# A change to a kernel

A Trainium2 kernel in Tile. Each change is traced through the code before it is run; then its result is given, and at the end why.

## The inputs

From the reference program:

~~~python
D_MODEL = 1024
BATCH = 1
SEQ = 512
DEPTH = 1
DEC_BATCH = 1
DEC_SEQ = 32
PAST_LEN = 1024
CHUNK = 64
Q_BLOCK = 128
DIFF_HEADS = 4
HEAD_DIM = 64
DIFF_WIDTH = DIFF_HEADS * 2 * HEAD_DIM
GMLP_GROUPS = 4
GMLP_CHUNK = 128
GMLP_GROUP_DIM = 128
GMLP_WIDTH = GMLP_GROUPS * GMLP_GROUP_DIM
MIX_WIDTH = DIFF_WIDTH + GMLP_WIDTH
IN_COLS = 3 * DIFF_WIDTH + 2 * GMLP_WIDTH
D_FF = 2816
N_MEM = 256
MEM_HEADS = 4
MEM_HEAD_DIM = D_MODEL // MEM_HEADS
LN_EPS = 1e-5
ALPHA = (2 * DEPTH) ** 0.25
BETA = (8 * DEPTH) ** -0.25
kernel_name = "hybrid_diffattn_gmlp_macaron_deepnorm_stream_step"
F32 = jnp.float32
_first_inputs = setup_inputs
_narrow_inputs = setup_inputs
~~~

The reference program's inputs, by name, type and shape:

~~~text
x_prompt: float32 [1, 512, 1024]
x_sample: float32 [1, 32, 1024]
cache_k: float32 [1, 1, 1024, 4, 2, 64]
cache_v: float32 [1, 1, 1024, 4, 128]
cache_mem_k: float32 [1, 1, 256, 4, 256]
cache_mem_v: float32 [1, 1, 256, 4, 256]
mem_prompt: float32 [1, 256, 1024]
ffn1_w_gu: float32 [1, 1024, 5632]
ffn1_w_down: float32 [1, 2816, 1024]
ln1_g: float32 [1, 1024]
ln1_b: float32 [1, 1024]
w_in: float32 [1, 1024, 2560]
lambda_q1: float32 [1, 64]
lambda_k1: float32 [1, 64]
lambda_q2: float32 [1, 64]
lambda_k2: float32 [1, 64]
subln_g: float32 [1, 128]
gmlp_ln_g: float32 [1, 512]
gmlp_ln_b: float32 [1, 512]
gmlp_ws: float32 [1, 4, 128, 128]
gmlp_bs: float32 [1, 4, 128]
w_out: float32 [1, 1024, 1024]
ln2_g: float32 [1, 1024]
ln2_b: float32 [1, 1024]
cross_wq: float32 [1, 1024, 1024]
cross_wk: float32 [1, 1024, 1024]
cross_wv: float32 [1, 1024, 1024]
cross_wo: float32 [1, 1024, 1024]
ln3_g: float32 [1, 1024]
ln3_b: float32 [1, 1024]
ffn2_w_gu: float32 [1, 1024, 5632]
ffn2_w_down: float32 [1, 2816, 1024]
ln4_g: float32 [1, 1024]
ln4_b: float32 [1, 1024]
~~~

## The kernel

This version passes the check below. Parts that the changes do not touch are left out, as marked.

~~~python
import itertools
import math
from contextlib import ExitStack
import concourse.bass as bass
import concourse.tile as tile
from concourse import mybir
from concourse.masks import make_identity
from concourse._compat import with_exitstack
F32 = mybir.dt.float32
F32R = mybir.dt.float32r
I32 = mybir.dt.int32
AF = mybir.ActivationFunctionType
ALU = mybir.AluOpType
AX = mybir.AxisListType
P = 128
D_MODEL = 1024
NK = 8
NP_TOK = 512
NS_TOK = 32
T = NP_TOK + NS_TOK
# ... lines 21 to 27 stand in the diff
NMEM = 256
ALPHA = 2.0 ** 0.25
LAM_INIT = 0.2
F32_MAX = 3.4e38
EPS = 1e-5
SLOPES = [2.0 ** (-2 * (h + 1)) for h in range(HEADS)]
# ... lines 34 to 39 stand in the diff
    "ck": (1, 2),
    "cmk": (1,),
    "cmv": (0, 1),
    "cv": (3,),
    "gv": (0, 1),
# ... lines 45 to 55 left out
GM_TAG = "scp"
SAMPLE_TAGS = ('pt', 'scp', 'acc', 'po')
ATT_TAG = "pt"
WOUT_K = (1, 4, 5, 7, 6, 0, 3, 2)
MID_ORDER = (
    "a0 a0 a0 a0 a0 a1 a0 a1 q2 a0 a0 a1 a0 a1 a1 a0 k2 a1 s0 a1 a1 a1 v1 a2 a1 q3 k3 a2 a2 a2 u1 a2 a2 "
    "a2 a2 w0 a3 a3 a2 a3 g1 x1 a3 a2 a3 a3 a3 n u0 a3 a3 s1 x0 u2 u3 m1 m3 m0 a3 m4 w1 x3 m2 y2 y1 x2 y0 "
# ... lines 63 to 72 left out
CROSS_ORDER = (
    "k4 k0 c0 c3 c2 c1 d3 d0 d2 d1 v1 k3 k5 k1 q6 k7 s0 k2 q4 s1 q7 k6 v0 s2 s7 q5 s3 o7 s4 s5 o2 t o0 o4 "
    "o1 o3 o5 s6 o6 p"
).split()
CROSS_WEIGHTS = {"t": (("cmk", 0), ("cmk", 1)), "p": (("cmv", 0), ("cmv", 1))}
for _i in range(8):
    CROSS_WEIGHTS[f"k{_i}"] = (("wk", _i),)
# ... lines 80 to 101 stand in the diff
    for step in MID_ORDER:
        order.extend(MID_WEIGHTS.get(step, ()))
    folded([("wout", m) for m in range(NK)])
    order.extend(("mem", i) for i in range(2))
    for step in CROSS_ORDER:
        order.extend(CROSS_WEIGHTS.get(step, ()))
    folded([("wo", m) for m in range(NK)])
# ... lines 109 to 115 stand in the diff
def layer_kernel(ctx, tc, d):
    nc = tc.nc
    V, S, G, PE, DMA = nc.vector, nc.scalar, nc.gpsimd, nc.tensor, nc.sync
    cnt = [0]
    def nm(s):
        cnt[0] += 1
        return f"{s}_{cnt[0]}"
    gp = ctx.enter_context(tc.tile_pool(name="gp", bufs=1))
    wp = ctx.enter_context(tc.tile_pool(name="wp", bufs=1))
    acc_pool = ctx.enter_context(tc.tile_pool(name="accp", bufs=2, space=bass.MemoryType.PSUM))
    aux_pool = ctx.enter_context(tc.tile_pool(name="auxp", bufs=2, space=bass.MemoryType.PSUM))
    def acc():
        return acc_pool.tile([P, 2, 512], F32, tag="acc", name=nm("acc"))
    def aux(tag):
        return aux_pool.tile([P, 512], F32, tag=tag, name=nm(tag), bufs=1)
    def scp():
        return aux_pool.tile([P, 512], F32, tag="scp", name=nm("scp"))
    def t1(dt=F32):
        return gp.tile([P, HALF], dt, tag="t1", name=nm("t1"), bufs=3)
    def lnt(tag, bufs, dt=F32):
        return gp.tile([P, HALF], dt, tag=tag, name=nm(tag), bufs=bufs)
    def tiny(w=8, dt=F32, tag="tiny"):
        return gp.tile([P, w], dt, tag=tag, name=nm(tag), bufs=16)
    order = stream_order()
    offs, o = {}, 0
    for e in order:
        if e not in offs:
            offs[e] = o
            o += P * stream_size(e)
    raws, split = {}, {}
    state = {"raw": 0, "split": 0, "next": 0}
    def pool_if(key):
        return G if key in POOL_W else V
    def copy_if(key, out, in_):
        if key in POOL_W:
            S.activation(out, in_, AF.Copy)
        else:
            V.tensor_copy(out, in_)
    def on_pool(i):
        return order[i] in POOL_W
    def parts(i, n):
        return [slice(0, FIRST), slice(FIRST, n)] if i == 0 else [slice(0, n)]
    def emit_raw(upto):
        while state["raw"] < min(upto, len(order)):
# ... lines 160 to 166 stand in the diff
            t = wp.tile([P, CH], F32, tag="raw", name=nm("raw"), bufs=3)
            for c in parts(i, n):
                state["dma"] = DMA.dma_start(out=t[:, c], in_=src[:, c])
                if i == 0 and c.start == 0:
                    DMA.dma_start(out=D[0], in_=d["xT"][0])
            raws[i] = t
            state["raw"] += 1
    def split_w(src, n, eng):
        hi = wp.tile([P, CH], F32R, tag="whi", name=nm("whi"), bufs=4)
        lo = wp.tile([P, CH], F32R, tag="wlo", name=nm("wlo"), bufs=4)
        S.activation(hi[:, :n], src, AF.Copy)
        eng.tensor_tensor(out=lo[:, :n], in0=src, in1=hi[:, :n].bitcast(F32), op=ALU.subtract)
# ... lines 179 to 204 stand in the diff
                "B": (self.s31, ("s3", "s1")),
# ... lines 206 to 221 stand in the diff
        def all(self):
            for f in ("sums", "A", "B", "C"):
                self.step(f)
            return self
# ... lines 226 to 231 stand in the diff
                mybir.DependencyInfo(mybir.DependencyClass.NoSync, mybir.DependencyReason.DATA), reason="turn",
            )
        turns[e] = last or ins
        return ins
    def emit_split(upto):
        while state["split"] < min(upto, len(order)):
            i = state["split"]
            emit_raw(i + 1)
            if by_seven(order[i]):
                emit_raw(i + 2)
                split[i] = Seven(raws.pop(i), raws.pop(i + 1))
                state["split"] += 2
                continue
            n = stream_size(order[i])
            raw = raws.pop(i)
            if order[i][0] == "mem":
                split[i] = (raw, None)
            else:
                hi = wp.tile([P, CH], F32R, tag="whi", name=nm("whi"), bufs=4)
                lo = wp.tile([P, CH], F32R, tag="wlo", name=nm("wlo"), bufs=4)
                eng = G if on_pool(i) else V
# ... lines 253 to 259 left out
    def chunks(key, n=1, ahead=1):
        i = state["next"]
        assert order[i][0] == key, (order[i], key)
        state["next"] = i + n
        emit_raw(i + n + 2)
        emit_split(i + n + ahead)
        return [split.pop(j) for j in range(i, i + n)]
# ... lines 267 to 280 left out
    def proj(ps, cols, ch, xh, xl, nk, ko=None):
        wh, wl = ch
        for i, k in enumerate(ko or range(nk)):
            ks = slice(k * P, (k + 1) * P)
            mm3(ps, cols, wh[:, ks], wl[:, ks], xh[k], xl[k], i == 0, i == nk - 1)
    def const(shape, dt=F32, name=None):
        return gp.tile(shape, dt, name=nm(name or "const"))
    lnp = const([P, 64], name="lnp")
    XH = [gp.tile([P, T], F32R, name=nm("xh")) for _ in range(NK)]
    XL = [gp.tile([P, T], F32R, name=nm("xl")) for _ in range(NK)]
    D = [gp.tile([P, T], F32, name=nm("res")) for _ in range(NK)]
    def split_x(k):
        S.activation(XH[k], D[k], AF.Copy)
        V.tensor_tensor(out=XL[k], in0=D[k], in1=XH[k].bitcast(F32), op=ALU.subtract)
    emit_raw(1)
    for k in range(1, NK):
        DMA.dma_start(out=D[k], in_=d["xT"][k])
# ... lines 298 to 300 left out
    DMA.dma_start(out=lnp, in_=d["lnp"])
# ... lines 302 to 311 left out
    V.tensor_scalar(out=gains, in0=gains, scalar1=-0.5, scalar2=None, op0=ALU.mult)
# ... lines 313 to 318 left out
        V.tensor_scalar(out=nv[:w, :n], in0=v[:w, :n], scalar1=-0.5, scalar2=None, op0=ALU.mult)
# ... lines 320 to 324 left out
        for _ in range(3):
# ... lines 326 to 335 left out
    class PostNorm:
        def __init__(self, idx, order, alpha=1.0, last=False):
            self.idx, self.order, self.alpha, self.last = idx, order, alpha, last
            self.shift, self.s, self.q = {}, {}, {}
            self.prev, self.count = {}, [0, 0]
        def add(self, m, hf, ps):
            a, b = HALVES[hf]
            n = b - a
            dm = D[m][:, a:b]
            i = self.count[hf]
            self.count[hf] += 1
            assert self.order[hf][i] == m
# ... lines 348 to 354 stand in the diff
                i_v = V.tensor_tensor(out=dm, in0=dm, in1=self.shift[hf], op=ALU.subtract)
                if i == NK - 2:
                    dn = D[self.order[hf][i + 1]][:, a:b]
                    V.scalar_tensor_tensor(
                        out=dn, in0=dn, scalar=self.alpha, in1=self.shift[hf], op0=ALU.mult, op1=ALU.subtract
                    )
            else:
                if hf == 1:
                    with tc.high_priority(offset=300):
                        self.m, self.v = aux("pt")[:, :n], aux("po")[:, :n]
# ... lines 365 to 371 stand in the diff
                self.prev[hf] = (dm, sq)
            elif i == NK - 1 and hf == 1:
                with tc.high_priority(offset=300):
                    PE.matmul(self.m, lhsT=ones1024, rhs=dm, start=False, stop=True)
# ... lines 376 to 382 stand in the diff
                G.tensor_tensor(out=self.s[hf], in0=s0, in1=dm, op=ALU.add)
                issued.append(G.tensor_tensor(out=self.q[hf], in0=q0, in1=sq, op=ALU.add))
                if i == NK - 1:
                    self.m, self.v = aux("pt")[:, :n], aux("po")[:, :n]
                    PE.matmul(self.m, lhsT=ones1024, rhs=self.s[hf], start=True, stop=True)
                    PE.matmul(self.v, lhsT=ones1024, rhs=self.q[hf], start=True, stop=True)
            return issued
        def finish(self, hf):
            a, b = HALVES[hf]
            on_pool = () if hf == 0 else POOL_LAST if self.last else POOL_LN
            mine = [m for m in self.order[hf] if m not in on_pool]
            early = mine[: 2 + hf]
            latest = []
            m2, f, r, ms = (lnt("ln", 4) for _ in range(4))
            def centre(m, eng=V, mean=self.m):
                dm = D[m][:, a:b]
                eng.tensor_tensor(out=dm, in0=dm, in1=mean, op=ALU.subtract)
# ... lines 400 to 463 left out
    def folded(keys):
        held = {}
        for hf, g in FOLDED:
            for j in range(4):
                m = 4 * g + j
                if (hf, g) != (1, 1):
                    held[m] = chunks(keys[m])[0]
                yield m, hf, held.pop(m) if hf else held[m]
            if (hf, g) == (0, 0):
                held.clear()
    def proj_into_norm(key, xh, xl, nk, ln, ko=None):
        todo, share = [], 0
        for i, (m, hf, ch) in enumerate(folded([key] * NK)):
            if i % 2 == 0:
                ps = acc()
            proj([ps[:, i % 2, :HALF]], [HALVES[hf]], ch, xh, xl, nk, ko)
            issued = ln.add(m, hf, ps[:, i % 2, :HALF])
            if ln.count[hf] == NK:
                todo = ln.finish(hf)
                share = -(-NK // (2 * NK - 1 - i)) if hf == 0 else NK
            with ExitStack() as es:
                if hf == 1:
                    for ins in issued:
                        es.enter_context(tc.issue_after(ins.ins))
                for f in todo[:share]:
                    f()
            todo = todo[share:]
    def both(ch, xh, xl, nk):
        ps = acc()
        proj([ps[:, 0, :HALF], ps[:, 1, :HALF]], HALVES, ch, xh, xl, nk)
        return ps[:, :, :HALF]
    def v3(t_):
# ... lines 496 to 519 stand in the diff
                        if f in ("t1", "t2"):
                            V.scalar_tensor_tensor(
                                out=t[f], in0=x0, scalar=-1.0, in1=x1, op0=ALU.mult, op1=ALU.subtract
# ... lines 523 to 583 stand in the diff
                turn(
                    V.scalar_tensor_tensor(
# ... lines 586 to 592 stand in the diff
                    turn(S.activation(ht[:, h1], s1, AF.Silu))
                    turn(
                        V.scalar_tensor_tensor(
# ... lines 596 to 649 stand in the diff
    base_s = mc.tile([P, 512], F32, name="base_s")
    base_n = mc.tile([P, NS_TOK], F32, name="base_n")
    gcol = mc.tile([P, 1], F32, name="gcol")
    cvec = mc.tile([P, 1], F32, name="cvec")
    comb = mc.tile([P, 64], F32, name="comb")
    grow = mc.tile([P, 512], F32, name="grow")
    brow = mc.tile([P, 512], F32, name="brow")
    bsr = mc.tile([P, 4, P], F32, name="bsr")
# ... lines 658 to 661 left out
    nlam = mc.tile([P, 1], F32, name="nlam")
    slope_s = [mc.tile([P, 1], F32, name=f"slope_s{pr}") for pr in range(2)]
    def mid_constants(temp):
        def neg_abs(dst, w, pats):
            ti = temp(I32)[:, :512]
            for p0, p1, b_ in pats:
                G.iota(ti[p0:p1, :w], pattern=[[-1, w]], base=b_, channel_multiplier=1)
            V.tensor_copy(dst, ti[:, :w])
            V.scalar_tensor_tensor(out=dst, in0=dst, scalar=-1.0, in1=dst, op0=ALU.mult, op1=ALU.min)
        neg_abs(base, 512, [(0, P, 384)])
        G.memset(base[0:64, 448:512], -1e30)
        neg_abs(base_s, 512, [(32 * j, 32 * j + 32, PAST) for j in range(4)])
        neg_abs(base_n, NS_TOK, [(32 * j, 32 * j + 32, 0) for j in range(4)])
        lam4 = temp(F32)[:, : 4 * HD]
        DMA.dma_start(out=lam4, in_=d["lam"].partition_broadcast(P))
        l2, le = tiny(), tiny()
        lw = t1()
# ... lines 679 to 687 left out
        V.tensor_tensor(out=nlam, in0=le[:, 1:2], in1=le[:, 0:1], op=ALU.subtract)
        V.tensor_scalar(out=nlam, in0=nlam, scalar1=-LAM_INIT, scalar2=None, op0=ALU.add)
        DMA.dma_start(out=gcol, in_=d["subln"])
        V.tensor_scalar(out=gcol, in0=gcol, scalar1=1.0 - LAM_INIT, scalar2=None, op0=ALU.mult)
        G.memset(cvec, 1.0)
        for j in (1, 3):
            G.tensor_copy(cvec[32 * j : 32 * j + 32], nlam[32 * j : 32 * j + 32])
        for pr in range(2):
            for j in range(2):
                G.memset(slope_s[pr][64 * j : 64 * j + 64], -SLOPES[2 * pr + j])
        idv = identF.rearrange("p (h m q) -> p h m q", h=2, m=2)
        V.tensor_tensor(
            out=comb.rearrange("p (h q) -> p h q", h=2), in0=idv[:, :, 0], in1=idv[:, :, 1], op=ALU.add
        )
        DMA.dma_start(out=grow, in_=d["glng"].partition_broadcast(P))
        V.tensor_scalar(out=grow, in0=grow, scalar1=0.5, scalar2=None, op0=ALU.mult)
        DMA.dma_start(out=brow, in_=d["glnb"].partition_broadcast(P))
        DMA.dma_start(out=bsr, in_=d["gbs"].partition_broadcast(P))
        wst = temp(F32)[:, :512]
        DMA.dma_start(out=wst, in_=d["gws"])
        for g in range(4):
            G.affine_select(
                out=wst[:, g * P : (g + 1) * P], in_=wst[:, g * P : (g + 1) * P],
                pattern=[[1, P]], compare_op=ALU.is_ge, fill=0.0, base=0, channel_multiplier=-1,
            )
        wsf = wst.rearrange("p (g t) -> p g t", g=4)
        S.activation(wsh, wsf, AF.Copy)
        V.tensor_tensor(out=wsl, in0=wsf, in1=wsh.bitcast(F32), op=ALU.subtract)
        DMA.dma_start(out=gcols, in_=d["glngc"])
        V.tensor_scalar(out=gcols, in0=gcols, scalar1=0.25, scalar2=None, op0=ALU.mult)
        DMA.dma_start(out=bcols, in_=d["glnbc"])
        V.tensor_scalar(out=bsr, in0=bsr, scalar1=0.5, scalar2=None, op0=ALU.mult)
        V.tensor_scalar(out=bcols, in0=bcols, scalar1=64.0, scalar2=None, op0=ALU.mult)
        sums = scp()
        for i, w_ in enumerate((wsh, wsl)):
            PE.matmul(sums, lhsT=ones128, rhs=w_.rearrange("p g t -> p (g t)"), start=i == 0, stop=i == 1)
        for g in range(4):
            V.scalar_tensor_tensor(
                out=bsr[:, g], in0=sums[:, g * P : (g + 1) * P], scalar=bcols[:, g : g + 1], in1=bsr[:, g],
                op0=ALU.mult, op1=ALU.add,
            )
    ffn("ffn1", PostNorm(0, FOLDED_ORDER), False, mid_constants)
    with tc.tile_pool(name="mid", bufs=1) as mp:
        def mt(tag, bufs, w=512, dt=F32):
            return mp.tile([P, w], dt, tag=tag, name=nm(tag), bufs=bufs)
        def psum(tag):
            return acc()[:, 0] if tag == "acc" else scp() if tag == "scp" else aux(tag)
        O = [mp.tile([P, T], F32, name=nm("o")) for _ in range(HEADS)]
        M = mp.tile([P, 4, T], F32, name="M")
        GT = mp.tile([P, 5, 512], F32, name="GT")
        QS = [[mp.tile([P, 2, P], F32R, name=nm("qs")) for _ in range(2)] for _ in range(2)]
        for pair in QS:
            for t_ in pair:
                G.memset(t_.bitcast(F32), 0.0)
# ... lines 742 to 752 left out
        def q_done(h, qk):
            hp = h % 2
# ... lines 755 to 769 left out
        def tok_major(ch, ps, tt):
            a, w = TOK_TILES[tt]
            for k in range(NK):
# ... lines 773 to 781 left out
                xh, xl = XH[k][:, a : a + w], XL[k][:, a : a + w]
# ... lines 783 to 906 left out
        def att_block(h, i, e, po):
            n = P * (i + 1)
            pt = psum(ATT_TAG)
            for kt in range(i + 1):
                ks = slice(kt * P, (kt + 1) * P)
# ... lines 912 to 915 left out
            for kt in range(i + 1):
                ks = slice(kt * P, (kt + 1) * P)
# ... lines 918 to 938 left out
        def attention(h):
            e = {0: att_weights(h, 0)}
            yield
            for i in range(4):
# ... lines 943 to 945 left out
                if i % 2 == 0:
                    po = aux("po").rearrange("p (b c) -> p b c", b=2)
# ... lines 948 to 953 left out
        def sample_scores(pr):
# ... lines 955 to 958 left out
            for c, n in enumerate(SW):
                sp = scp()
# ... lines 961 to 988 left out
            pt, pn = psum(SAMPLE_TAGS[0]), psum(SAMPLE_TAGS[1])
            for c, n in enumerate(SW):
# ... lines 991 to 994 left out
                for kt in range(n // w):
                    k0 = (4 * c + kt) * 64
                    dst = pt[:, k0 : k0 + 64] if c < 2 else pn[:NS_TOK, :64]
# ... lines 998 to 1004 left out
        def sample_pv(pr, tT):
            cv = chunks("cv", 2)
            po = psum(SAMPLE_TAGS[2])[:, :256]
# ... lines 1008 to 1040 left out
        def first_qk(hf):
            cs = slice(*HALVES[hf])
# ... lines 1043 to 1056 left out
        held = chunks("v", 2), chunks("gv", 2)
# ... lines 1058 to 1074 left out
        blocks = {h: attention(h) for h in range(HEADS)}
        weights = {}
        steps = {
# ... lines 1078 to 1090 left out
        for step in MID_ORDER:
# ... lines 1092 to 1097 left out
    with tc.tile_pool(name="cross", bufs=1) as cp:
        def t3(dt=F32):
            return cp.tile([P, 512], dt, tag="t3", name=nm("t3"), bufs=3)
        def ptile():
            return cp.tile([P, 512], F32R, tag="pt", name=nm("pt"), bufs=10)
        def qt():
            return cp.tile([P, T], F32R, tag="cq", name=nm("cq"), bufs=24)
        MTH, MTL = [], []
        mk_mem = chunks("mem", 2)
        for i in range(2):
            raw = mk_mem[i][0]
            for j in range(2):
                a, b = qt(), qt()
                src = raw[:, j * 512 : (j + 1) * 512]
# ... lines 1112 to 1128 left out
        def mem_values(c):
            chs = chunks("wv", 4)
            cs = slice(c * 512, (c + 1) * 512)
            for mt in range(2):
                ps = acc()[:, 0]
                for k in range(NK):
                    wh, wl = (t_[:, (k % 2) * 512 : (k % 2) * 512 + 512] for t_ in chs[k // 2])
                    xh, xl = (t_[k][:, mt * P : (mt + 1) * P] for t_ in (MTH, MTL))
# ... lines 1137 to 1153 left out
        done = []
        started = {}
        def q_half(m, hf):
# ... lines 1157 to 1159 left out
            cs = slice(*HALVES[hf])
# ... lines 1161 to 1167 left out
        def softmax_T(ps, n_maps):
# ... lines 1169 to 1179 left out
            pt = aux(("pt", "po")[len(done) % 2])
# ... lines 1181 to 1205 left out
        def cross_values(h, hf):
            pth, ptl = PT.pop((h, hf))
            po = acc()[:, 0]
# ... lines 1209 to 1217 left out
            for et in range(2):
                kk = 2 * h + et
                src = po[:, et * 256 : (et + 1) * 256]
                cs = slice(256 * hf, 256 * hf + 256)
# ... lines 1222 to 1242 left out
        def sample_cross_values():
# ... lines 1244 to 1260 left out
            po = ps[:, 0]
            for et in range(2):
                PE.transpose(po[:, 256 + et * P : 256 + (et + 1) * P], f[:, et * P : (et + 1) * P], identF)
            for kk in range(NK):
                a = 256 + (kk % 2) * P + (kk // 2) * NS_TOK
                src = po[:, a : a + NS_TOK]
# ... lines 1267 to 1269 left out
        steps = {
# ... lines 1271 to 1280 left out
        for step in CROSS_ORDER:
# ... lines 1282 to 1284 left out
def pack(inputs):
# ... lines 1286 to 1290 left out
    def mtile(w, c0):
        k = w.shape[0] // P
        return w[:, c0 : c0 + P].reshape(k, P, P).transpose(1, 0, 2).reshape(P, k * P)
    def ktile(w, c0, i):
        return w[2 * i * P : 2 * (i + 1) * P, c0 : c0 + 512].reshape(2, P, 512).transpose(1, 0, 2).reshape(P, CH)
    def rows4(w, i):
        return w[4 * i * P : 4 * (i + 1) * P].reshape(4, P, 256).transpose(1, 0, 2).reshape(P, CH)
    w_in = a("w_in")[0]
    gu = {"ffn1": a("ffn1_w_gu")[0], "ffn2": a("ffn2_w_gu")[0]}
    dn = {"ffn1": a("ffn1_w_down")[0], "ffn2": a("ffn2_w_down")[0]}
    sq = {"wout": a("w_out")[0], "wk": a("cross_wk")[0], "wq": a("cross_wq")[0], "wo": a("cross_wo")[0]}
    wv = a("cross_wv")[0]
    dff = dn["ffn1"].shape[0]
    ckT = a("cache_k")[0, 0].transpose(1, 2, 3, 0).reshape(HEADS, P, PAST)
    cv = a("cache_v")[0, 0]
    cmkT = a("cache_mem_k")[0, 0].reshape(NMEM, D_MODEL).T.reshape(NK, P, NMEM)
    cmv = a("cache_mem_v")[0, 0].reshape(NMEM, D_MODEL)
    memT = a("mem_prompt")[0].T.reshape(NK, P, NMEM)
    def block(e):
        k = e[0]
# ... lines 1311 to 1317 stand in the diff
        if k in ("v", "gv"):
            c0 = (1024 if k == "v" else 2048) + 256 * (e[1] // 2)
            return rows4(w_in[:, c0 : c0 + 256], e[1] % 2)
        if k in sq:
            return mtile(sq[k], e[1] * P)
        if k == "wv":
            return ktile(wv, 512 * (e[1] // 4), e[1] % 4)
        if k == "ck":
            return ckT[e[1]]
        if k == "cv":
            return rows4(cv[:, 2 * (e[1] // 2) : 2 * (e[1] // 2) + 2].reshape(PAST, 256), e[1] % 2)
        if k == "mem":
            return memT[4 * e[1] : 4 * e[1] + 4].transpose(1, 0, 2).reshape(P, CH)
        if k == "cmk":
            return cmkT[4 * e[1] : 4 * e[1] + 4].transpose(1, 0, 2).reshape(P, CH)
        if k == "cmv":
            return cmv[e[1] * P : (e[1] + 1) * P]
        raise KeyError(k)
    ws = np.concatenate([np.ascontiguousarray(block(e)).reshape(-1) for e in dict.fromkeys(stream_order())])
# ... lines 1337 to 1367 left out
    for name, shape in OUTS.items():
# ... lines 1369 to 1389 left out
~~~

## The check

Each version is built for the chip and then run in the instruction-level simulator with its race detector on. The run must end, and the outputs must be finite and agree with the reference within bounds. A version can fail by a data race, a semaphore race, a deadlock, NaN or inf, wrong values, a read of memory that it has not written, or a refusal by the build. The simulator fills memory that was never written with NaN and refuses most reads of bytes that still belong to an earlier tile. Tile gives a tile its slot at its first write; tiles of one tag take their slots in the order in which the code first writes them, while other ready work may be reordered; a deadlock over slots is found when the kernel is built.

## Change 1, to the kernel above

~~~diff
--- before.py
+++ after.py
@@ -21,7 +21,10 @@
 HALF = 272
 HALVES = ((0, HALF), (HALF, T))
 TOK_TILES = ((0, 128), (128, 128), (256, 128), (384, 128), (512, 32))
-PIECES = ((0, 6), (6, 14), (14, 22))
+PIECES = {
+    "ffn1": ((0, 2), (2, 8), (8, 14), (14, 22)),
+    "ffn2": ((0, 2), (2, 8), (8, 14), (14, 22)),
+}
 HEADS = 4
 HD = 64
 PAST = 1024
@@ -34,6 +37,7 @@
 CH = 1024
 FIRST = 512
 SEVEN = {"ffn1": range(2, 22), "ffn2": range(4, 22)}
+SEVEN_DOWN = {"ffn1": ((2, 8), (8, 14)), "ffn2": ((2, 8), (8, 14))}
 POOL_LN = (7,)
 POOL_LAST = (6, 7)
 POOL_W = {
@@ -80,22 +84,36 @@
     CROSS_WEIGHTS[f"q{_i}"] = CROSS_WEIGHTS[f"c{_i}"] = (("wq", _i),)
 for _i in range(2):
     CROSS_WEIGHTS[f"v{_i}"] = tuple(("wv", 4 * _i + j) for j in range(4))
+def ffn_steps(tag):
+    steps, m = [], 0
+    for lo, hi in PIECES[tag]:
+        while m < hi:
+            n = 4 if tag == "ffn2" and m == 0 else 1
+            steps.append((range(m, m + n),))
+            m += n
+        steps.append((lo, hi))
+        if (lo, hi) in SEVEN_DOWN[tag]:
+            steps.insert(-1, (range(m, m + 1),))
+            m += 1
+    return steps
 def stream_order():
     order = []
     def folded(entries):
         order.extend(entries + entries[:4])
     def ffn(tag):
-        for lo, hi in PIECES:
-            gu = [(tag + s, m) for m in range(lo, hi) for s in "gu"]
-            if tag == "ffn2" and lo == 0:
-                folded(gu[:8])
-                gu = gu[8:]
-            order.extend(gu)
-            down = [(tag + "d", lo, hi, m) for m in range(NK)]
-            if hi == PIECES[-1][1]:
-                folded(down)
+        for step in ffn_steps(tag):
+            if len(step) == 1:
+                gu = [(tag + s, m) for m in step[0] for s in "gu"]
+                if len(step[0]) > 1:
+                    folded(gu)
+                else:
+                    order.extend(gu)
             else:
-                order.extend(down)
+                down = [(tag + "d", *step, m) for m in range(NK)]
+                if step == PIECES[tag][-1]:
+                    folded(down)
+                else:
+                    order.extend(down)
     ffn("ffn1")
     first = [("q", 0), ("k", 0), ("q", 1), ("k", 1)]
     order.extend(first + [("v", 0), ("v", 1), ("gv", 0), ("gv", 1)] + first)
@@ -109,7 +127,11 @@
     ffn("ffn2")
     return order
 def by_seven(e):
+    if e[0].endswith("d"):
+        return e[1:3] in SEVEN_DOWN[e[0][:4]]
     return e[0][:4] in SEVEN and e[0][4:] in ("g", "u") and e[1] in SEVEN[e[0][:4]]
+def second_of_seven(e):
+    return by_seven(e) and (e[3] % 2 == 1 if e[0].endswith("d") else e[0][4] == "u")
 def stream_size(e):
     return (e[2] - e[1]) * P if e[0].endswith("d") else CH
 @with_exitstack
@@ -160,7 +182,7 @@
             i = state["raw"]
             n = stream_size(order[i])
             src = d["ws"][offs[order[i]] : offs[order[i]] + P * n].rearrange("(p n) -> p n", p=P)
-            if by_seven(order[i]) and order[i][0][4] == "u":
+            if second_of_seven(order[i]):
                 raws[i] = load_sums(i, src)
                 state["raw"] += 1
                 continue
@@ -179,26 +201,29 @@
         return hi, lo
     def load_sums(i, up):
         fp = state["fp"]
-        gate = d["ws"][offs[order[i - 1]] : offs[order[i - 1]] + P * CH].rearrange("(p n) -> p n", p=P)
-        h0, h1 = slice(0, FIRST), slice(FIRST, CH)
-        s31 = fp.tile([P, CH], F32, tag="s31", name=nm("s31"), bufs=2)
-        a22 = fp.tile([P, CH], F32, tag="a22", name=nm("a22"), bufs=1)
-        DMA.dma_start(out=s31[:, h0], in_=gate[:, h0])
-        DMA.dma_start(out=s31[:, h1], in_=up[:, h0])
+        n = stream_size(order[i])
+        gate = d["ws"][offs[order[i - 1]] : offs[order[i - 1]] + P * n].rearrange("(p n) -> p n", p=P)
+        b0, b1 = slice(0, n // 2), slice(n // 2, n)
+        s31 = fp.tile([P, CH], F32, tag="s31", name=nm("s31"), bufs=2)[:, :n]
+        a22 = fp.tile([P, CH], F32, tag="a22", name=nm("a22"), bufs=1)[:, :n]
+        DMA.dma_start(out=s31[:, b0], in_=gate[:, b0])
+        DMA.dma_start(out=s31[:, b1], in_=up[:, b0])
         G.dma_start(out=s31, in_=up, accum_op=ALU.add)
-        state["dma"] = DMA.dma_start(out=a22[:, h0], in_=up[:, h1])
+        state["dma"] = DMA.dma_start(out=a22[:, b0], in_=up[:, b1])
         return s31, a22
     class Seven:
         def __init__(self, g, u):
-            self.g, (self.s31, self.a22), self.w, self.done = g, u, {}, set()
+            (self.s31, self.a22), self.w, self.done = u, {}, set()
+            self.n = self.a22.shape[1] // 2
+            self.g = g[:, : 2 * self.n]
         def step(self, f):
             if f in self.done:
                 return
             self.done.add(f)
-            fp = state["fp"]
-            s2, s4 = self.a22[:, FIRST:], self.g[:, FIRST:]
+            fp, n = state["fp"], self.n
+            s2, s4 = self.a22[:, n:], self.g[:, n:]
             if f == "sums":
-                turn(V.tensor_tensor(out=s2, in0=self.s31[:, FIRST:], in1=self.g[:, :FIRST], op=ALU.add))
+                turn(V.tensor_tensor(out=s2, in0=self.s31[:, n:], in1=self.g[:, :n], op=ALU.add))
                 return
             src, names = {
                 "A": (self.g, ("a11", "a12")),
@@ -206,16 +231,14 @@
                 "C": (self.a22, ("a22", "s2")),
                 "D": (s4, ("s4",)),
             }[f]
-            n = src.shape[1]
             if f == "D":
-                hi, lo = (fp.tile([P, n], F32R, tag=t, name=nm(t), bufs=1) for t in ("whi4", "wlo4"))
+                hi, lo = (fp.tile([P, FIRST], F32R, tag=t, name=nm(t), bufs=1)[:, :n] for t in ("whi4", "wlo4"))
             else:
-                hi, lo = (wp.tile([P, n], F32R, tag=t, name=nm(t), bufs=4) for t in ("whi", "wlo"))
+                hi, lo = (wp.tile([P, CH], F32R, tag=t, name=nm(t), bufs=4)[:, : 2 * n] for t in ("whi", "wlo"))
             turn(S.activation(hi, src, AF.Copy))
-            eng = V
-            turn(eng.tensor_tensor(out=lo, in0=src, in1=hi.bitcast(F32), op=ALU.subtract))
+            turn(V.tensor_tensor(out=lo, in0=src, in1=hi.bitcast(F32), op=ALU.subtract))
             for j, b in enumerate(names):
-                c = slice(j * FIRST, (j + 1) * FIRST)
+                c = slice(j * n, (j + 1) * n)
                 self.w[b] = hi[:, c], lo[:, c]
             if f == "A":
                 G.tensor_tensor(out=s4, in0=s4, in1=s2, op=ALU.add)
@@ -226,6 +249,8 @@
     turns = {}
     def turn(ins, last=None):
         e = ins.ins.engine
+        if not state.get("turns"):
+            return ins
         if e in turns:
             tc.add_manual_dep(
                 ins.ins, turns[e].ins.name,
@@ -348,7 +373,7 @@
             if i < NK - 1:
                 V.scalar_tensor_tensor(out=dm, in0=dm, scalar=self.alpha, in1=ps, op0=ALU.mult, op1=ALU.add)
                 if i == 0:
-                    sp, near = scp(), lnt("lnq", 2, F32R)
+                    sp, near = scp(), lnt("hp", 6, F32R)
                     S.activation(near, dm, AF.Copy)
                     PE.matmul(sp[:, :n], lhsT=ones128, rhs=near, start=True, stop=True)
                     self.shift[hf] = sp[:, :n]
@@ -365,7 +390,7 @@
                         PE.matmul(self.m, lhsT=ones1024, rhs=self.s[hf], start=True, stop=False)
                         PE.matmul(self.v, lhsT=ones1024, rhs=self.q[hf], start=True, stop=False)
                 i_v = V.tensor_tensor(out=dm, in0=dm, in1=ps, op=ALU.add)
-            sq = lnt("lnq", 2)
+            sq = lnt("hp", 6)
             i_s = S.activation(sq, dm, AF.Square)
             issued = [i_v, i_s]
             if i == 0:
@@ -376,7 +401,7 @@
                     PE.matmul(self.v, lhsT=ones1024, rhs=sq, start=False, stop=True)
             else:
                 if i == 1:
-                    self.s[hf], self.q[hf] = lnt("lns", 4), lnt("lns", 4)
+                    self.s[hf], self.q[hf] = lnt("hp", 6), lnt("hp", 6)
                     s0, q0 = self.prev.pop(hf)
                 else:
                     s0, q0 = self.s[hf], self.q[hf]
@@ -496,24 +521,93 @@
         return t_.rearrange("p (h n) -> p h n", n=HALF)
     def ffn(tag, ln, split_start, meanwhile=None):
         with tc.tile_pool(name=nm("ffn"), bufs=1) as fp:
-            H_bufs = 16
+            pieces, seven_down = PIECES[tag], SEVEN_DOWN[tag]
+            H_bufs = 23 if split_start else 22
+            ft_bufs = 4 if split_start else 3
             state["fp"] = fp
-            def gate_up(hh, hl, pg, pu):
-                n = hh.shape[1]
-                sg, ht = (fp.tile([P, T], F32, tag="ft", name=nm("ft"), bufs=2) for _ in range(2))
-                sv, hv = (t_[:, :n].rearrange("p (h n) -> p h n", n=HALF) for t_ in (sg, ht))
-                S.activation(sv, pg, AF.Silu)
-                V.scalar_tensor_tensor(out=hv, in0=sv, scalar=0.5, in1=pu, op0=ALU.mult, op1=ALU.mult)
-                S.activation(hh, ht[:, :n], AF.Copy)
-                V.tensor_tensor(out=hl, in0=ht[:, :n], in1=hh.bitcast(F32), op=ALU.subtract)
+            def htile():
+                return fp.tile([P, T], F32R, tag="H", name=nm("H"), bufs=H_bufs)
+            def ftile(dt=F32):
+                return fp.tile([P, T], dt, tag="ft", name=nm("ft"), bufs=ft_bufs)
+            def split_h(hi, lo, src):
+                turn(S.activation(hi, src, AF.Copy))
+                turn(V.tensor_tensor(out=lo, in0=src, in1=hi.bitcast(F32), op=ALU.subtract))
+            class Whole:
+                def __init__(self):
+                    self.hi, self.lo = htile(), htile()
+                def begin(self):
+                    self.f = ftile()
+                    return self.f
+                def part(self, cs):
+                    split_h(self.hi[:, cs], self.lo[:, cs], self.f[:, cs])
+                def steps(self):
+                    return [lambda: self.part(slice(0, T))]
+            class Pair:
+                def block(self, f):
+                    if f == "b11":
+                        return self.e[:, h0], self.e[:, h1]
+                    ts, cs = {
+                        "b21": (self.o, h0), "b22": (self.o, h1),
+                        "t1": (self.t13, h0), "t3": (self.t13, h1), "t4": (self.t42, h0), "t2": (self.t42, h1),
+                    }[f]
+                    return [t_[:, cs] for t_ in ts]
+                def first(self):
+                    self.e = htile()
+                    split_h(self.e[:, h0], self.e[:, h1], self.fe[:, h0])
+                    turn(
+                        V.scalar_tensor_tensor(
+                            out=self.fe[:, h0], in0=self.fe[:, h0], scalar=-1.0, in1=self.fe[:, h1],
+                            op0=ALU.mult, op1=ALU.subtract,
+                        )
+                    )
+                def o_split(self):
+                    self.o, self.t42, self.t13 = ((htile(), htile()) for _ in range(3))
+                    split_h(*self.o, self.fo)
+                def t3(self):
+                    turn(V.tensor_tensor(out=self.fe[:, h1], in0=self.fo[:, h1], in1=self.fe[:, h1], op=ALU.subtract))
+                def t2_t4(self):
+                    fe, fo = self.fe, self.fo
+                    turn(
+                        V.scalar_tensor_tensor(
+                            out=fo[:, h1], in0=fe[:, h0], scalar=-1.0, in1=fo[:, h1], op0=ALU.mult, op1=ALU.subtract
+                        )
+                    )
+                    turn(V.tensor_tensor(out=fo[:, h0], in0=fo[:, h0], in1=fo[:, h1], op=ALU.subtract))
+                def t42_split(self):
+                    split_h(*self.t42, self.fo)
+                def t13_split(self):
+                    split_h(*self.t13, self.fe)
+            class Half:
+                def __init__(self, pair, odd):
+                    self.pair, self.odd = pair, odd
+                def begin(self):
+                    self.f = ftile()
+                    if self.odd:
+                        self.pair.fo = self.f
+                    else:
+                        self.pair.fe = self.f
+                    return self.f
+                def steps(self):
+                    p = self.pair
+                    return [p.o_split, p.t3, p.t2_t4, p.t42_split, p.t13_split] if self.odd else [p.first]
+                def part(self, cs):
+                    if cs.stop == T:
+                        for f in self.steps():
+                            f()
+            def gate_up(h, cs, pg, pu):
+                ft = h.begin() if cs.start == 0 else h.f
+                fv = ft[:, cs].rearrange("p (h n) -> p h n", n=HALF)
+                S.activation(fv, pg, AF.Silu)
+                V.scalar_tensor_tensor(out=fv, in0=fv, scalar=0.5, in1=pu, op0=ALU.mult, op1=ALU.mult)
+                h.part(cs)
             B = {}
             def combine():
-                for f in ("t2", "t3", "t1", "t4"):
+                for f in ("t2", "t3", "t4"):
                     B[f] = [fp.tile([P, 4, HALF], F32R, name=nm("tb")) for _ in range(2)]
                 for k in range(4):
                     b11, b12 = D[k][:, :HALF], D[k][:, HALF:]
                     b21, b22 = D[k + 4][:, :HALF], D[k + 4][:, HALF:]
-                    t = {f: part() for f in B}
+                    t = {f: part() for f in (*B, "t1")}
                     for f, x0, x1 in (
                         ("t1", b11, b12), ("t2", t["t1"], b22), ("t3", b22, b12), ("t4", b21, t["t2"])
                     ):
@@ -523,61 +617,79 @@
                             )
                         else:
                             G.tensor_tensor(out=t[f], in0=x0, in1=x1, op=ALU.subtract)
+                        if f == "t1":
+                            continue
                         S.activation(B[f][0][:, k], t[f], AF.Copy)
                         V.tensor_tensor(
                             out=B[f][1][:, k], in0=t[f], in1=B[f][0][:, k].bitcast(F32), op=ALU.subtract
                         )
+            def t1_late(*ks):
+                ft = ftile()
+                for k, t in zip(ks, (ft[:, h0], ft[:, h1])):
+                    turn(
+                        V.scalar_tensor_tensor(
+                            out=t, in0=D[k][:, h0], scalar=-1.0, in1=D[k][:, h1], op0=ALU.mult, op1=ALU.subtract
+                        )
+                    )
+                    split_h(XH[k][:, h1], XL[k][:, h1], t)
             def block(f, k):
+                if f == "t1":
+                    return XH[k][:, HALF:], XL[k][:, HALF:]
                 if f in B:
                     return [t_[:, k] for t_ in B[f]]
                 kk = k + 4 * (f[1] == "2")
                 cs = slice(*HALVES[int(f[2]) - 1])
                 return XH[kk][:, cs], XL[kk][:, cs]
-            def product(ps, w, f, first):
+            def product(ps, w, f, first, blocks=block, nk=NK // 2):
                 wh, wl = w
                 chain = []
-                for k in range(4):
+                for k in range(nk):
                     ks = slice(k * P, (k + 1) * P)
-                    xh, xl = block(f, k)
+                    xh, xl = blocks(f, k)
                     for i, (w_, x_) in enumerate(((wh, xh), (wh, xl), (wl, xh))):
                         chain.append(
                             PE.matmul(
-                                ps, lhsT=w_[:, ks], rhs=x_, start=first and k + i == 0, stop=k == 3 and i == 2,
+                                ps, lhsT=w_[:, ks], rhs=x_, start=first and k + i == 0, stop=k == nk - 1 and i == 2,
                                 skip_group_check=True,
                             )
                         )
                 turn(chain[0], chain[-1])
             def part():
-                return fp.tile([P, HALF], F32, tag="pp", name=nm("pp"), bufs=6)
+                return lnt("hp", 6)
             tail, units = [], itertools.count()
             def finish_tail(n=9):
                 for f in tail[:n]:
                     f()
                 del tail[:n]
             h0, h1 = slice(0, HALF), slice(HALF, T)
-            def gate_up_seven(hh, hl):
+            def pair_of_tiles():
                 now, nxt = seven()
+                state["turns"] = True
+                pa, px, py = scp()[:, :HALF], acc()[:, 0, :HALF], aux(("pt", "po")[next(units) % 2])[:, :HALF]
+                return now, (nxt.step if isinstance(nxt, Seven) else lambda f: None), (pa, px, py)
+            def gate_up_seven(h):
+                now, step, (pa, px, py) = pair_of_tiles()
                 w = now.w
-                step = nxt.step if isinstance(nxt, Seven) else lambda f: None
-                pa, px, py = scp()[:, :HALF], acc()[:, 0, :HALF], aux(("pt", "po")[next(units) % 2])[:, :HALF]
                 s1, u2, y1 = (part() for _ in range(3))
-                ht = fp.tile([P, T], F32, tag="ft", name=nm("ft"), bufs=2)
                 product(pa, w["a11"], "b11", True)
                 finish_tail(1)
                 now.step("D")
                 turn(S.activation(s1, pa, AF.Copy))
-                finish_tail()
+                finish_tail(1)
                 product(px, w["s2"], "t2", True)
                 turn(V.tensor_tensor(out=u2, in0=px, in1=s1, op=ALU.subtract))
                 step("sums")
                 step("A")
                 product(py, w["s3"], "t3", True)
                 turn(V.tensor_tensor(out=y1, in0=py, in1=s1, op=ALU.subtract))
+                finish_tail(2)
                 product(pa, w["a12"], "b21", False)
+                ht = h.begin()
                 turn(S.activation(ht[:, h0], pa, AF.Silu))
                 product(px, w["s1"], "t1", False)
                 turn(V.tensor_tensor(out=y1, in0=px, in1=y1, op=ALU.add))
                 step("B")
+                finish_tail(1)
                 step("C")
                 product(py, w["a22"], "t4", False)
                 turn(V.tensor_tensor(out=u2, in0=py, in1=u2, op=ALU.add))
@@ -586,7 +698,10 @@
                         out=ht[:, h0], in0=ht[:, h0], scalar=0.5, in1=u2, op0=ALU.mult, op1=ALU.mult
                     )
                 )
+                finish_tail(1)
                 product(px, w["s4"], "b22", False)
+                rest = [*tail]
+                tail.clear()
                 def tail1():
                     turn(V.tensor_tensor(out=s1, in0=px, in1=s1, op=ALU.subtract))
                 def tail2():
@@ -596,54 +711,111 @@
                             out=ht[:, h1], in0=ht[:, h1], scalar=-0.5, in1=y1, op0=ALU.mult, op1=ALU.mult
                         )
                     )
-                    turn(S.activation(hh, ht, AF.Copy))
-                    turn(V.tensor_tensor(out=hl, in0=ht, in1=hh.bitcast(F32), op=ALU.subtract))
-                tail.extend((tail1, tail2))
-            for pi, (lo, hi) in enumerate(PIECES):
-                hhs, hls = [], []
+                tail.extend((tail1, tail2, *rest, *h.steps()))
+            def down_seven(m, pairs):
+                now, step, (pa, px, py) = pair_of_tiles()
+                w = now.w
+                s1, u2, y1 = (part() for _ in range(3))
+                def mul(ps, w_, f, first):
+                    product(ps, w_, f, first, lambda f_, k: pairs[k].block(f_), len(pairs))
+                def add(eng, dst, a_, op):
+                    turn(eng.tensor_tensor(out=dst, in0=dst, in1=a_, op=op))
+                mul(pa, w["a11"], "b11", True)
+                finish_tail(1)
+                now.step("D")
+                turn(S.activation(s1, pa, AF.Copy))
+                finish_tail()
+                mul(px, w["s2"], "t2", True)
+                turn(V.tensor_tensor(out=u2, in0=px, in1=s1, op=ALU.subtract))
+                step("sums")
+                step("A")
+                mul(py, w["s3"], "t3", True)
+                turn(V.tensor_tensor(out=y1, in0=py, in1=s1, op=ALU.subtract))
+                mul(pa, w["a12"], "b21", False)
+                add(V, D[m][:, h0], pa, ALU.add)
+                mul(px, w["s1"], "t1", False)
+                turn(V.tensor_tensor(out=y1, in0=px, in1=y1, op=ALU.add))
+                add(G, D[m + 1][:, h1], y1, ALU.subtract)
+                step("B")
+                step("C")
+                mul(py, w["a22"], "t4", False)
+                turn(V.tensor_tensor(out=u2, in0=py, in1=u2, op=ALU.add))
+                add(V, D[m + 1][:, h0], u2, ALU.add)
+                mul(px, w["s4"], "b22", False)
+                def tail1():
+                    turn(V.tensor_tensor(out=s1, in0=px, in1=s1, op=ALU.subtract))
+                    add(G, D[m][:, h1], s1, ALU.add)
+                tail.append(tail1)
+            def is_seven():
+                i = state["next"]
+                return i < len(order) and by_seven(order[i])
+            hs, pairs = {}, {}
+            def new_tiles(lo, hi):
+                by_pairs = (lo, hi) in seven_down
                 for m in range(lo, hi):
-                    hhs.append(fp.tile([P, T], F32R, tag="H", name=nm("H"), bufs=H_bufs))
-                    hls.append(fp.tile([P, T], F32R, tag="H", name=nm("H"), bufs=H_bufs))
-                m = lo
-                while m < hi:
-                    if m == 0 and split_start:
+                    if not by_pairs:
+                        hs[m] = None
+                    elif m % 2 == 0:
+                        pairs[m] = Pair()
+                        hs[m], hs[m + 1] = Half(pairs[m], 0), Half(pairs[m], 1)
+            def tile_of(m):
+                if hs[m] is None:
+                    hs[m] = Whole()
+                return hs[m]
+            for lo, hi in pieces:
+                new_tiles(lo, hi)
+            for step in ffn_steps(tag):
+                if len(step) == 1:
+                    m = step[0][0]
+                    if len(step[0]) > 1:
                         for j, hf, ch in folded([tag + "g", tag + "u"] * 4):
                             if j % 2 == 0:
                                 ps = acc()
                             proj([ps[:, j % 2, :HALF]], [HALVES[hf]], ch, XH, XL, NK)
                             if j % 2:
-                                cs = slice(*HALVES[hf])
                                 gate_up(
-                                    hhs[j // 2][:, cs], hls[j // 2][:, cs], ps[:, 0:1, :HALF], ps[:, 1:2, :HALF]
+                                    tile_of(j // 2), slice(*HALVES[hf]), ps[:, 0:1, :HALF], ps[:, 1:2, :HALF]
                                 )
-                        m += 4
                         combine()
                     elif m in SEVEN[tag]:
-                        gate_up_seven(hhs[m - lo], hls[m - lo])
-                        m += 1
-                        if m == hi:
-                            finish_tail()
-                            turns.clear()
+                        if m == SEVEN[tag][0]:
+                            tail.extend(
+                                (lambda: t1_late(0, 1), lambda: t1_late(2, 3))
+                            )
+                        gate_up_seven(tile_of(m))
                     else:
-                        if not split_start and m == 0:
+                        if m == 0:
                             combine()
                         pg = both(chunks(tag + "g")[0], XH, XL, NK)
                         pu = both(chunks(tag + "u")[0], XH, XL, NK)
-                        gate_up(hhs[m - lo], hls[m - lo], pg, pu)
-                        m += 1
-                nk = hi - lo
-                if pi < len(PIECES) - 1:
-                    for m in range(NK):
-                        if meanwhile and pi == 0 and m == 1:
-                            with tc.issue_after(state["dma"].ins):
-                                meanwhile(lambda dt: fp.tile([P, T], dt, tag="ft", name=nm("ft"), bufs=2))
-                        ps = both(chunks(tag + "d")[0], hhs, hls, nk)
-                        V.scalar_tensor_tensor(
-                            out=v3(D[m]), in0=v3(D[m]), scalar=ALPHA if pi == 0 else 1.0, in1=ps,
-                            op0=ALU.mult, op1=ALU.add,
+                        gate_up(tile_of(m), slice(0, T), pg, pu)
+                else:
+                    lo, hi = step
+                    nk = hi - lo
+                    if step in seven_down:
+                        for m in range(0, NK, 2):
+                            down_seven(m, [pairs[k] for k in range(lo, hi, 2)])
+                    elif step != pieces[-1]:
+                        for m in range(NK):
+                            if meanwhile and lo == 0 and m == 1:
+                                with tc.issue_after(state["dma"].ins):
+                                    meanwhile(ftile)
+                            ps = both(
+                                chunks(tag + "d")[0], [hs[k].hi for k in range(lo, hi)],
+                                [hs[k].lo for k in range(lo, hi)], nk,
+                            )
+                            V.scalar_tensor_tensor(
+                                out=v3(D[m]), in0=v3(D[m]), scalar=ALPHA if lo == 0 else 1.0, in1=ps,
+                                op0=ALU.mult, op1=ALU.add,
+                            )
+                    else:
+                        proj_into_norm(
+                            tag + "d", [hs[k].hi for k in range(lo, hi)], [hs[k].lo for k in range(lo, hi)], nk, ln
                         )
-                else:
-                    proj_into_norm(tag + "d", hhs, hls, nk, ln)
+                if not is_seven():
+                    finish_tail()
+                    turns.clear()
+                    state["turns"] = False
     mid_consts = tc.tile_pool(name="midc", bufs=1)
     mc = mid_consts.__enter__()
     base = mc.tile([P, 512], F32, name="base")
@@ -1311,7 +1483,10 @@
         if k.startswith("ffn"):
             f, s = k[:4], k[4]
             if s == "d":
-                return mtile(dn[f][e[1] * P : e[2] * P], e[3] * P)
+                ks = range(e[1], e[2])
+                if by_seven(e):
+                    ks = [*ks[::2], *ks[1::2]]
+                return mtile(np.concatenate([dn[f][k_ * P : (k_ + 1) * P] for k_ in ks]), e[3] * P)
             return mtile(gu[f], e[1] * P + (dff if s == "u" else 0))
         if k in ("q", "k", "u"):
             return mtile(w_in, {"q": 0, "k": 512, "u": 1536}[k] + e[1] * P)
~~~

### Trace

1. The hunks in order.
 - `PIECES` becomes a dict with four pieces per FFN; `SEVEN_DOWN` names (2,8) and (8,14) for both.
 - `ffn_steps`, `stream_order`, `by_seven` and `second_of_seven` set the weight order.
 - `emit_raw`, `load_sums` and `Seven` take sizes from `stream_size` (tags raw, s31, a22, whi, wlo, whi4, wlo4).
 - `turn` gets a `state["turns"]` gate.
 - `PostNorm` moves lnq and lns to tag "hp", bufs 6.
 - `ffn`: tag "H" has 22 or 23 bufs, "ft" 3 or 4; new classes `Whole`, `Pair`, `Half`; t1 leaves `B` for halves of XH and XL; `down_seven` uses the scp, acc and pt/po banks; "pp" becomes "hp".
 - `pack` orders the rows of a seven down block as evens, then odds.

2. Stream order. For ffn1, `ffn_steps` gives gate/up 0 and 1, down (0,2), gate/up 2 to 7, then gate/up 8 inserted before down (2,8). Next come 9 to 13, gate/up 14 inserted before down (8,14), then 15 to 21 and down (14,22). For ffn2 the first step is range(0,4), so m reaches 4 past hi=2 and down (0,2) follows; the same two inserts occur. `stream_order` and `ffn` both walk this list, so the assert in `chunks` sees matching keys. Closed.

3. Seven for a down block. Sizes: (2,8) gives n = 6*128 = 768, so `load_sums` uses b0 = 0:384 and b1 = 384:768. `self.n = self.a22.shape[1] // 2` is 384. The a22 buffer: `DMA.dma_start(out=a22[:, b0], in_=up[:, b1])` writes 0:384, and "sums" writes 384:768 before "C" reads the whole. `self.g = g[:, : 2 * self.n]` covers what the raw load wrote. Does `product` with nk=3 stay inside? ks reaches 3*128 = 384, the width of each half. Closed. The `pack` order ks[::2] then ks[1::2] puts even tiles in the first half, matching b11 from `fe` and b21 from `fo`. The pairs of output blocks are m and m+1, adjacent in the stream; `second_of_seven` tests e[3] odd. Agrees.

4. Space in ffn1, per partition. H grows 16 to 22: 6*2176 = +13056. ft grows 2 to 3: +2176. The t1 pair leaves `B`: 2*4*272*4 = -8704. Tags lnq (2) and lns (4) go: -6*1088 = -6528. "pp" of 6 becomes "hp" of 6: 0, if no left-out line uses the old tags. The net is 0. ffn2 adds 4352 more, at a point where the constants' pool cannot be seen; no total can be formed.

5. t1 in XH. `t1_late` writes `XH[k][:, h1]` for k 0 to 3, which held b12 of those tiles. Does a later product read b12? The blocks used are b11, t2, t3, b21, t1, t4 and b22; b21 and b22 are rows 4 to 7. b12 of rows 0 to 3 is not read again. The entries sit in `tail` before the first seven; `finish_tail(1)` twice emits both before `product(px, w["s1"], "t1", False)`. For m=2 of ffn1 `both` has already read XH whole. Closed. D is read there: in ffn1 down (0,2) has added into D before m=2. Does t1 then come from changed D? `D[m]` was scaled by ALPHA and accumulated at "lo == 0" before the seven at m=2 starts, since down (0,2) precedes gate/up 2 in the list. `t1_late` reads `D[k][:, h0]` and `D[k][:, h1]`, while b11, t2, t3 and t4 came from the original x. In ffn1 t1 is therefore built from ALPHA*x plus a partial down product, which differs from the x the other blocks hold. In ffn2, with SEVEN from 4, down (0,2) also lies ahead of m=4. The emission puts the reads after the writes, and Tile keeps that read-after-write. The result would be a finite wrong t1, a certain fault of values if the run reaches its end.

6. Tag "H" in ffn1. The call is `ffn("ffn1", PostNorm(0, FOLDED_ORDER), False, mid_constants)`, so split_start is False and `H_bufs = 23 if split_start else 22` gives 22. Count the tiles:
 - `Whole`: hi and lo, 2.
 - `Pair`: e is 1; `self.o, self.t42, self.t13 = ((htile(), htile()) for _ in range(3))` is 6; 7 in all.
 - Piece (0,2): 4, readers end with down (0,2).
 - Piece (2,8): 3 pairs, 21. The inserted m=8 is an even `Half`, whose `first` writes one e: 22. It fits. m=9's six come in a tail after down (2,8), when 21 are free.
 - Piece (8,14): 21. The inserted m=14 belongs to (14,22), which is not in `seven_down`, so `tile_of(14)` is a `Whole`: 2 more, 23.

7. When is that 23rd tile first written, and can a slot be free by then? m=13 leaves tail [tail1, tail2, o_split, t3, t2_t4, t42_split, t13_split]. In m=14 the counts 1, 1, 2, 1, 1 take six; rest = [t13_split]. The tail then is [tail1, tail2, t13_split, Whole.part]. The first `down_seven(0, ...)` runs `finish_tail(1)`, then `finish_tail()` with n=9: everything left, before `mul(px, w["s2"], "t2", True)`. There t13 takes slots 20 and 21, hi of m=14 takes 22, and lo needs a 23rd.

8. Who could give one back? All seven tiles of each pair are read in every `down_seven`: e by b11, o by b21 and b22, t42 by t4 and t2, t13 by t1 and t3. The last reads are in `down_seven(6, ...)`. hi is read by the last down piece. So no slot frees until the fourth down pair.

9. Can the rest overtake the lo write? It is `turn(V.tensor_tensor(out=lo, ...))`, and `state["turns"]` was set True by `pair_of_tiles`. The next V instruction, `turn(V.tensor_tensor(out=u2, in0=px, in1=s1, ...))`, carries a dependency on it. `mul(px, w["s1"], "t1", False)` accumulates into px after that read, and the next pair's "sums" also wait on V. Thus the fourth pair's products wait on V, V waits on lo, and lo waits on a slot those products must release. This is a cycle, whatever the scheduling priorities.

10. ffn2 at the same point, if called with split_start true as its four-wide start implies: 21 + 2 = 23 against 23. It fits.

11. Legality of new operands: `add(G, D[m + 1][:, h1], y1, ...)` and `add(G, D[m][:, h1], s1, ...)` take SBUF only; the PSUM operands pa, px and py go to V or S, one per instruction. The Trainium skill's PSUM page bars GpSimd from PSUM and allows VectorE one PSUM tensor input; both hold.

12. Weighing. The slot cycle on "H" in ffn1 is certain on every schedule and is met when the kernel is built, before any number exists; the t1 values of step 5 would come after a run. Space cannot be summed but shows zero growth in ffn1. The forecast is that the build reports a deadlock at the lo tile of m=14.

Verdict before the run: it deadlocks (chance of passing: 4 in 100).

### Result

The version deadlocked.

~~~text
DeadlockException: Deadlock detected!
Tile s31_507_3107 (needed by I-3109, InstDMACopy from kernel.py::209) is waiting for a slot of tag 's31' of pool 'ffn_34' (bufs=2); all of that tag's slots are held by s31_473_2892, s31_490_3002.
Tile a22_491_3003 (needed by I-3007, InstDMACopy from kernel.py::212) is waiting for a slot of tag 'a22' of pool 'ffn_34' (bufs=1); all of that tag's slots are held by a22_474_2893.
Tile raw_523_3210 (needed by I-3211, InstDMACopy from kernel.py::191) is waiting for a slot of tag 'raw' of pool 'wp' (bufs=3); all of that tag's slots are held by raw_472_2890, raw_489_3000, raw_506_3105.
Tile H_447_2749 (needed by I-2924, InstTensorTensor from kernel.py::534) is waiting for a slot of tag 'H' of pool 'ffn_34' (bufs=22); all of that tag's slots are held by H_284_1682, H_373_2268, H_374_2269, H_375_2270, H_376_2271, H_377_2272, H_378_2273, H_397_2410, H_416_2541, H_417_2542, H_418_2543, H_419_2544, H_420_2545, H_421_2546, H_440_2683, H_446_2748, H_461_2816, H_462_2817, H_463_2818, H_464_2819, H_465_2820, H_466_2821.
If the tiles on a line above must be live at the same time, raise bufs= for their tag or give some of them another tag.
  line 1545, in kernel: with tile.TileContext(nc, schedule_with_timeline_sim=True) as tc:
~~~

## Trying a fix

Steps 6 to 9 found it: H_447, wanted at kernel.py::534, is tile 14's lo; H_446 is its hi, and the other 21 holders are (8,14)'s pairs. The s31, a22 and raw lines follow. Step 5's changed D in `t1_late` needs mending too.

~~~diff
--- before.py
+++ after.py
@@ -93,5 +93,5 @@
             m += n
         steps.append((lo, hi))
-        if (lo, hi) in SEVEN_DOWN[tag]:
+        if (lo, hi) in SEVEN_DOWN[tag] and (tag == "ffn2" or hi < PIECES[tag][-1][0]):
             steps.insert(-1, (range(m, m + 1),))
             m += 1
@@ -779,8 +779,4 @@
                         combine()
                     elif m in SEVEN[tag]:
-                        if m == SEVEN[tag][0]:
-                            tail.extend(
-                                (lambda: t1_late(0, 1), lambda: t1_late(2, 3))
-                            )
                         gate_up_seven(tile_of(m))
                     else:
@@ -793,4 +789,7 @@
                     lo, hi = step
                     nk = hi - lo
+                    if lo == 0:
+                        t1_late(0, 1)
+                        t1_late(2, 3)
                     if step in seven_down:
                         for m in range(0, NK, 2):
~~~

In ffn1, gate/up 14 now follows down (8,14), so "H" peaks at 21 there and at 22 with tile 8; no pool grows. `stream_order`, `pack` and `ffn` share the new order. The t1 sums now read D before down (0,2) scales it, after the whole products that need b12 are issued. Two short-lived "ft" tiles come earlier. The risk left is a second slot cycle or space trouble in ffn2, or a fault in omitted lines. Chance of passing: 77 in 100.

The patched version passed the check.

The pass confirms that the build's slot cycle is gone and that outputs agree in the simulator; the patched version was not run on a chip. The patch cures the fault for the check. In `ffn1` it gives up the overlap of gate/up 14 with the tail of tile 13, while `ffn2` keeps its insert. No run tested the `t1_late` move alone. Raising `H_bufs` to 23 in `ffn1` is another place, with its space untested.

## Why change 1 failed

The deciding rule is the stated one: a tile takes its slot at its first write, and waits there while all slots of its tag are held. That wait becomes a deadlock when every release depends on it, as here. The count stands in the code and in the message. Before the change each piece's gate/up steps ended before its down block, and none of the next piece was moved ahead. The widest piece had 8 tiles, so its `hi` and `lo` filled exactly the 16 slots of `H_bufs`.

On a chip. The build stops while the instructions are being ordered, so no program exists and nothing reaches a chip.

The trace in hindsight. The forecast of a deadlock was right. Steps 6 to 9 decided it, and the message bears them out.

Step 10 rests on an inferred `split_start` for `ffn2`, and step 4 on a space total that cannot be formed. The patched version passes with 23 slots there and with unchanged pool sizes, which agrees with both.

Step 5's second fault agrees with the printed order but was never run by itself, since the build stopped first. The patched version does not have it: `t1_late` is now emitted at the head of down (0,2), before D is changed.

To carry over. When a step is moved ahead of a block that holds a tag's tiles to its end, count the tag's live tiles at the moved step's first write. If they exceed the slots, check whether the releasing reads wait for that write, through data or through a forced engine order.
